# A change to a kernel

A Trainium2 kernel in Tile. Each change is traced through the code before it is run; then its result is given, and at the end why.

## The inputs

From the reference program:

~~~python
D_MODEL = 1024
BATCH = 1
SEQ = 512
DEPTH = 2
N_META = 16
NORM_EPS = 1e-6
CHUNK = 128
CONV_K = 4
N_BRANCH = 4
RWKV_WIDTH = D_MODEL
RWKV_HEAD = 64
RWKV_HEADS = RWKV_WIDTH // RWKV_HEAD
RWKV_W_RANK = 64
RWKV_A_RANK = 64
RWKV_G_RANK = 128
RWKV_V_RANK = 32
RWKV_LN_EPS = 64e-5
SSM_WIDTH = D_MODEL
SSM_HEAD = 64
SSM_HEADS = SSM_WIDTH // SSM_HEAD
SSM_GROUPS = 4
SSM_STATE = 128
RET_HEADS = 8
RET_QK_WIDTH = D_MODEL // 2
RET_V_WIDTH = D_MODEL
RET_QK_HEAD = RET_QK_WIDTH // RET_HEADS
RET_V_HEAD = RET_V_WIDTH // RET_HEADS
ROPE_BASE = 10000.0
LRU_WIDTH = D_MODEL
LRU_BLOCKS = 8
LRU_BLOCK = LRU_WIDTH // LRU_BLOCKS
LRU_C = 8.0
FFN_HIDDEN = -(-8 * D_MODEL // (3 * 256)) * 256
RWKV_SIZES = (RWKV_WIDTH, RWKV_WIDTH, RWKV_WIDTH, RWKV_W_RANK, RWKV_A_RANK, RWKV_G_RANK)
SSM_XBC = SSM_WIDTH + 2 * SSM_GROUPS * SSM_STATE
SSM_SIZES = (SSM_WIDTH, SSM_XBC, SSM_HEADS)
RET_SIZES = (RET_QK_WIDTH, RET_QK_WIDTH, RET_V_WIDTH, RET_V_WIDTH)
~~~

The reference program's inputs, by name, type and shape:

~~~text
x: float32 [1, 512, 1024]
meta: float32 [16, 1024]
norm_mix: float32 [2, 1024]
norm_ffn: float32 [2, 1024]
w_in: float32 [2, 1024, 15632]
rwkv_mu: float32 [2, 3328]
rwkv_w2: float32 [2, 64, 1024]
rwkv_a2: float32 [2, 64, 1024]
rwkv_g2: float32 [2, 128, 1024]
rwkv_vec: float32 [2, 6, 1024]
rwkv_rk: float32 [2, 16, 64]
rwkv_v0: float32 [1, 1024]
rwkv_v1: float32 [1, 1024, 32]
rwkv_v2: float32 [1, 32, 1024]
ssm_conv_w: float32 [2, 4, 2048]
ssm_conv_b: float32 [2, 2048]
ssm_dt_bias: float32 [2, 16]
ssm_a_log: float32 [2, 16]
ssm_d: float32 [2, 16]
ssm_norm: float32 [2, 1024]
lru_conv_w: float32 [2, 4, 1024]
lru_conv_b: float32 [2, 1024]
lru_w_gate: float32 [2, 2, 8, 128, 128]
lru_b_gate: float32 [2, 2, 1024]
lru_lambda: float32 [2, 1024]
w_branch: float32 [2, 4, 1024, 1024]
w_out: float32 [2, 1024, 1024]
w_ffn_in: float32 [2, 1024, 5632]
w_ffn_out: float32 [2, 2816, 1024]
final_norm: float32 [1024]
~~~

## The kernel

This version passes the check below. Parts that the changes do not touch are left out, as marked.

~~~python
import math
from contextlib import ExitStack
import numpy as np
import concourse.bacc as bacc
import concourse.bass as bass
import concourse.tile as tile
from concourse import mybir
from concourse.bass_utils import run_bass_kernel_spmd
F32 = mybir.dt.float32
F32R = mybir.dt.float32r
AF = mybir.ActivationFunctionType
ALU = mybir.AluOpType
PSUM = bass.MemoryType.PSUM
MUL, ADD, SUB, MIN, MAX = ALU.mult, ALU.add, ALU.subtract, ALU.min, ALU.max
DEPTH = 2
D = 1024
NT = 8
T = 528
H2 = 264
META = 16
FH = 2816
NF = FH // 128
C64 = 9
PAD = 48
TP = T + PAD
CL = 88
NC = 6
RWKV0, SSM0, RET0, LRU0, GATE0 = 0, 3328, 6416, 9488, 11536
PCOLS = [
# ... lines 30 to 33 left out
POFF, NPAR = {}, 0
# ... lines 35 to 37 left out
CCOLS = [("ident", 128), ("ones", 128), ("hb", 128), ("cent", 128), ("tri", 128), ("cau", 88),
         ("qdec", 4 * 88), ("kdec", 4 * 88), ("cdec", 4), ("cos", T), ("sin", T)]
COFF, NCST = {}, 0
# ... lines 41 to 43 left out
SOON = 1000
DENSE = 5.4
OTHERS = 8 * (2 * DENSE + 2.6) + DENSE + 4 * (6 * DENSE + 10.4) + 4 * (6 * DENSE + 14.3)
F1, F2, F3 = 48.0, 33.0, 170.0
UV = 2
GK = 2, 3, 3
NCST0 = COFF["qdec"]
def _constants():
    c = np.zeros((128, NCST), np.float32)
    def put(name, a):
        a = np.asarray(a)
        c[: a.shape[0], COFF[name]:COFF[name] + a.shape[1]] = a
# ... lines 56 to 73 left out
    put("cos", np.tile(np.cos(ang), (4, 1)))
    put("sin", np.tile(np.concatenate([-np.sin(ang), np.sin(ang)]), (2, 1)))
    return c
class _Em:
    def __init__(self, ctx, tc, io):
        self.ctx, self.tc, self.nc, self.io = ctx, tc, tc.nc, io
        self.reqs = []
        self.raws, self.nraw = [], 0
        self.wq = None
        self.dq = 0
    def pool(self, name, bufs, space=None, stack=None, side=None):
        kw = {} if space is None else {"space": space}
        if side:
            kw["side"] = side
        return (stack or self.ctx).enter_context(
            self.tc.tile_pool(name=name, bufs=bufs, reuse_waits="tile", **kw))
    def t(self, pool, cols, tag, bufs=None, dt=F32, parts=128):
        shape = [parts] + (list(cols) if isinstance(cols, (list, tuple)) else [cols])
        kw = {} if bufs is None else {"bufs": bufs}
        return pool.tile(shape, dt, tag=tag, name=tag, **kw)
    def soon(self):
        return self.tc.high_priority(offset=SOON)
# ... lines 96 to 111 left out
    def c(self, name, rows=slice(0, 128)):
        w = dict(CCOLS)[name]
        return self.cst[rows, COFF[name]:COFF[name] + w]
    def par(self, name, j=0, n=1, rows=slice(0, 128)):
        o = POFF[name] + j
        return self.pt[rows, o:o + n]
    def load_params(self, l):
        self.pt = self.t(self.cp, NPAR, "par")
        self.nc.sync.dma_start(out=self.pt, in_=self.io["par"][l])
# ... lines 121 to 130 left out
        def ts(out, in_, a, b):
            nc.vector.tensor_scalar(out=out, in0=in_, scalar1=a, scalar2=b, op0=MUL, op1=ADD)
# ... lines 133 to 166 left out
    def load_raw(self):
        raw = self.t(self.wp, [8, 128], "raw", bufs=3)
        self.nc.sync.dma_start(out=raw, in_=self.io["w"][self.nraw])
        self.nraw += 1
        self.raws.append(raw)
    def blocks8(self, reqs):
# ... lines 173 to 176 left out
        self.reqs.extend(reqs + [None] * (8 - len(reqs)))
        hi = self.t(self.wp, [8, 128], "whi", bufs=3, dt=F32R)
        lo = self.t(self.wp, [8, 128], "wlo", bufs=3, dt=F32R)
        n = len(reqs)
        with self.soon():
            nc.scalar.activation(hi[:, :n], raw[:, :n], AF.Copy)
            nc.vector.tensor_tensor(out=lo[:, :n], in0=raw[:, :n], in1=hi[:, :n].bitcast(F32), op=SUB)
        return hi, lo
    def wide(self, n=T):
        ps = self.t(self.psd, [2, 512], "d")
        return ps[:, :, :H2] if n == T else ps[:, 0:1, :n]
    def bank(self, pool):
        return self.t(pool, 512, "s")
    def dense(self, src, c0, X, nk=8, tok=0, n=T, ncol=128):
        nc = self.nc
        name, idx = src
        ps = self.wide(n)
        for k0 in range(0, nk, 8):
            ks = range(k0, min(nk, k0 + 8))
            hi, lo = self.blocks8([(name, idx, k * 128, c0, ncol) for k in ks])
            for k in ks:
                for w, xi in ((hi, 0), (hi, 1), (lo, 0)):
                    xv = v2(X[k][xi][:, tok:tok + n])
                    for h in range(xv.shape[1]):
                        nc.tensor.matmul(ps[:, h], w[:, k - k0], xv[:, h],
                                         start=(k == 0 and w is hi and xi == 0), stop=(k == nk - 1 and w is lo))
        return ps
    def dense_half(self, ws, X, nk, ts):
        ps = self.t(self.psd, [2, 512], "d")[:, 0, :ts.stop - ts.start]
        for k in range(nk):
            hi, lo = ws[k // 8]
            for w, xi in ((hi, 0), (hi, 1), (lo, 0)):
                self.nc.tensor.matmul(ps, w[:, k % 8], X[k][xi][:, ts],
                                      start=(k == 0 and w is hi and xi == 0), stop=(k == nk - 1 and w is lo))
        return ps
    def split(self, x, hpool, htag, ltag, bufs=None, n=T):
        nc = self.nc
        hi = self.t(hpool, T, htag, bufs=bufs, dt=F32R)[:, :n]
        lo = self.t(hpool, T, ltag, bufs=bufs, dt=F32R)[:, :n]
        nc.scalar.activation(hi, x, AF.Copy)
        nc.vector.tensor_tensor(out=lo, in0=x, in1=hi.bitcast(F32), op=SUB)
        return hi, lo
    def halves(self, pool, pairs, use, rows=128):
        n = pairs[0][1].shape[-1]
        w = H2 if n == T else n
        for o in range(0, n, w):
            ps = self.bank(pool)[:rows, :w]
            for i, (lhsT, rhs) in enumerate(pairs):
                self.nc.tensor.matmul(ps, lhsT, rhs[:, o:o + w], start=(i == 0), stop=(i == len(pairs) - 1))
            with self.soon():
                use(ps, slice(o, o + w))
    def norm_begin(self, wname, n):
        self.nw, self.nn, self.nacc = wname, n, None
        self.U = []
    def norm_add(self, j, s, split=True, eng=None):
# ... lines 232 to 234 left out
        if split:
            hi = self.t(self.hp, T, "hh", dt=F32R)[:, :n]
            lo = self.t(self.hp, T, "hl", dt=F32R)[:, :n]
            nc.scalar.activation(hi, s, AF.Copy, scale=self.par(self.nw, j))
            nc.vector.scalar_tensor_tensor(out=lo, in0=s, scalar=self.par(self.nw, j), in1=hi.bitcast(F32),
                                           op0=MUL, op1=SUB)
            self.U.append((hi, lo))
        sq = self.t(self.np, T, "nsq", bufs=3)[:, :n]
        nc.scalar.activation(sq, s, AF.Square)
# ... lines 244 to 246 left out
    def norm_end(self):
        r = self.nr = self.t(self.np, T, "nr")[:, :self.nn]
        with self.soon():
            self.halves(self.psm, [(self.c("ones"), self.nacc)], lambda ps, ts: self.nc.scalar.activation(
                r[:, ts], ps, AF.Ln, bias=self.bias[1e-6], scale=1.0 / D))
            self.nc.scalar.activation(r, r, AF.Exp, scale=-0.5)
    def normed(self, j, s):
        y = self.t(self.np, T, "nhn", bufs=2)[:, :self.nn]
        self.nc.vector.scalar_tensor_tensor(out=y, in0=s, scalar=self.par(self.nw, j), in1=self.nr, op0=MUL, op1=MUL)
        return y
    def conv(self, ps, p, tag, wcol, stride, bcol, j, bufs=None):
        nc = self.nc
        xc = self.t(p, T + 3, tag, bufs=bufs)
        nc.gpsimd.memset(xc[:, T:T + 3], 0.0)
        with self.soon():
            nc.scalar.activation(v2(xc[:, :T]), ps, AF.Identity, bias=self.par(bcol, j),
                                 scale=self.par(wcol, 3 * stride + j))
            for d in (1, 2, 3):
                nc.vector.scalar_tensor_tensor(out=v2(xc[:, d:d + T]), in0=ps,
                                               scalar=self.par(wcol, (3 - d) * stride + j),
                                               in1=v2(xc[:, d:d + T]), op0=MUL, op1=ADD)
        return xc[:, :T]
# ... lines 269 to 274 left out
        ps = self.dense(("w_in", l), LRU0 + j * 128, X)
# ... lines 276 to 308 left out
    def ret_consts(self, p):
        n = NCST - NCST0
        self.rc = self.t(p, n, "rc", bufs=1)
        self.nc.gpsimd.dma_start(out=self.rc, in_=self.io["cst"][:, NCST0:])
    def rcc(self, name, rows=slice(0, 128)):
        o, w = COFF[name] - NCST0, dict(CCOLS)[name]
        return self.rc[rows, o:o + w]
    def rope(self, ps, p, tag, dec, j):
# ... lines 317 to 328 left out
        nc.vector.tensor_tensor(
            out=r.rearrange("p (c x) -> p c x", c=NC), in0=x.rearrange("p (c x) -> p c x", c=NC),
            in1=self.rcc(dec)[:, j * CL:(j + 1) * CL].unsqueeze(1).broadcast_to([128, NC, CL]), op=MUL)
        return r
    def transposes(self, src, use):
        nc = self.nc
        k = src.shape[0]
        for a in range(2):
            ps = self.bank(self.psm)[:CL, :3 * k]
            for c in range(3):
                o = (3 * a + c) * CL
                nc.tensor.transpose(ps[:, c * k:c * k + k], src[:, o:o + CL], self.c("ident")[:k, :k])
            with self.soon():
                use(ps, a)
    def ret(self, l, j, X, p, out):
# ... lines 344 to 366 left out
        def halfview(t, a):
            return t[:, 3 * a:3 * a + 3].rearrange("p c x -> p (c x)")
        self.transposes(kr, lambda ps, a: nc.scalar.activation(halfview(kT, a), ps, AF.Copy))
        vTs, scs = [], []
        for e in range(2):
# ... lines 372 to 376 left out
            for a in range(2):
# ... lines 378 to 382 left out
                with self.soon():
                    nc.vector.tensor_tensor(
                        out=sc[:, a * H2:(a + 1) * H2].rearrange("p (c x) -> p c x", c=3),
                        in0=ps.rearrange("p (c x) -> p c x", c=3),
                        in1=self.c("cau", slice(0, CL)).unsqueeze(1).broadcast_to([CL, 3, CL]), op=MUL)
            scs.append(sc)
            yield 2.2
        R = self.t(p, [NC, 128], "R")
# ... lines 391 to 426 left out
    def group(self, fs, after=False):
        for i, f in enumerate(fs):
            ins = f()
            ins = getattr(ins, "ins", ins)
            if i or after:
                self.tc.add_manual_dep(
                    ins, self.glast.name,
                    mybir.DependencyInfo(mybir.DependencyClass.NoSync, mybir.DependencyReason.DATA),
                    reason="accumulation groups of one bank")
            self.glast = ins
    def ssm_common(self, l, X):
        with ExitStack() as st:
            yield from self._ssm_common(l, X, self.pool("dt", 1, stack=st), self.cp)
    def _ssm_common(self, l, X, p, keep):
        nc = self.nc
        ps = self.dense(("w_in", l), SSM0 + 3072, X, ncol=16)
# ... lines 443 to 460 left out
        self.een = self.t(keep, [16, NC], "een", bufs=1)
        nc.gpsimd.dma_start(out=self.een, in_=end.unsqueeze(0).broadcast_to([128, 16, NC]))
        pt = self.bank(self.psm)
        for i, a in enumerate((ac2, dt)):
# ... lines 465 to 478 left out
    def ssm_xbc(self, l, m, X, p, tag):
        nc = self.nc
        ps = self.dense(("w_in", l), SSM0 + 1024 + m * 128, X)
        xc = self.conv(ps, p, tag, "scw", 16, "scb", m)
        th = self.t(p, T, "M", bufs=3)
        nc.scalar.activation(th, xc, AF.Tanh, scale=0.5)
        nc.vector.scalar_tensor_tensor(out=xc, in0=th, scalar=1.0, in1=xc, op0=ADD, op1=MUL)
        return xc
    def ssm(self, l, g, X, p, out):
# ... lines 488 to 506 left out
        for a in range(2):
# ... lines 508 to 511 left out
            with self.soon():
                nc.vector.scalar_tensor_tensor(
                    out=cbm[:, a * H2:(a + 1) * H2].rearrange("p (c x) -> p c x", c=3),
                    in0=ps.rearrange("p (c x) -> p c x", c=3), scalar=0.25,
                    in1=self.c("cau", slice(0, CL)).unsqueeze(1).broadcast_to([CL, 3, CL]), op0=MUL, op1=MUL)
        BT = self.t(p, [NC, 128], "BT", parts=CL)
        self.transposes(Bs, lambda ps, a: nc.scalar.activation(
            BT[:, 3 * a:3 * a + 3].rearrange("p c x -> p (c x)"), ps, AF.Copy, scale=0.5))
        xdt = self.t(p, [NC, 4, 64], "xdt", parts=CL)
        for e in range(2):
            self.transposes(xs[e], lambda ps, a: nc.vector.tensor_tensor(
                out=xdt[:, 3 * a:3 * a + 3, 2 * e:2 * e + 2, :],
                in0=ps.rearrange("p (c h x) -> p c h x", c=3, h=2),
                in1=self.dtT[:, 3 * a:3 * a + 3, 4 * g + 2 * e:4 * g + 2 * e + 2].unsqueeze(3)
                .broadcast_to([CL, 3, 2, 64]), op=MUL))
        yield 4.0
        S = self.t(p, [NC, 256], "S")
        nc.gpsimd.memset(S[:, 0], 0.0)
        for c in range(NC - 1):
            xde = self.t(p, [4, 64], "xde", bufs=2, parts=CL)
            nc.vector.tensor_tensor(out=xde, in0=xdt[:, c], in1=self.dec[:, c, hs].unsqueeze(2)
                                    .broadcast_to([CL, 4, 64]), op=MUL)
            ps = self.bank(self.psm)[:, :256]
            nc.tensor.matmul(ps, BT[:, c], xde.rearrange("p h x -> p (h x)"), start=True, stop=True)
            with self.soon():
                if c == 0:
                    nc.vector.tensor_copy(S[:, 1], ps)
                else:
                    nc.vector.tensor_tensor(out=S[:, c + 1].rearrange("p (h x) -> p h x", h=4),
                                            in0=S[:, c].rearrange("p (h x) -> p h x", h=4),
                                            in1=self.een[:, hs, c:c + 1].broadcast_to([128, 4, 64]), op=MUL)
                    nc.vector.tensor_tensor(out=S[:, c + 1], in0=S[:, c + 1], in1=ps, op=ADD)
        yield 2.5
        ys = []
        for e in range(2):
# ... lines 547 to 549 left out
            for i in range(2):
                acb = self.t(p, T, "acb")
                nc.gpsimd.dma_start(out=acb, in_=self.acd[h0 + i:h0 + i + 1].broadcast_to([128, T]))
                M = self.t(p, T, "M", bufs=3, parts=CL)
                nc.vector.tensor_tensor(
                    out=M.rearrange("p (c x) -> p c x", c=NC), in0=acb[:CL].rearrange("p (c x) -> p c x", c=NC),
                    in1=self.acT[:, :, h0 + i:h0 + i + 1].broadcast_to([CL, NC, CL]), op=SUB)
                nc.scalar.activation(y[i * 64:i * 64 + 64], acb[i * 64:i * 64 + 64], AF.Exp,
                                     bias=self.bias[math.log(0.5)][i * 64:i * 64 + 64])
                nc.vector.tensor_scalar(out=M, in0=M, scalar1=0.0, scalar2=None, op0=MIN)
                nc.scalar.activation(M, M, AF.Exp)
                nc.vector.tensor_tensor(out=M, in0=M, in1=cbm, op=MUL)
                Ms.append(M)
            for a in range(2):
                ts = slice(a * H2, (a + 1) * H2)
                ps = self.bank(self.psm)[:, :H2]
                for c in range(3 * a, 3 * a + 3):
                    nc.tensor.matmul(ps[:, (c - 3 * a) * CL:(c - 3 * a + 1) * CL], S[:, c, e * 128:e * 128 + 128],
                                     Cs[:, c * CL:(c + 1) * CL], start=True, stop=True)
                with self.soon():
                    nc.vector.tensor_tensor(out=y[:, ts], in0=ps, in1=y[:, ts], op=MUL)
                ps = self.bank(self.psm)[:, :H2]
                for i in range(2):
                    for c in range(3 * a, 3 * a + 3):
                        nc.tensor.matmul(ps[i * 64:i * 64 + 64, (c - 3 * a) * CL:(c - 3 * a + 1) * CL],
                                         xdt[:, c, 2 * e + i], Ms[i][:, c * CL:(c + 1) * CL], start=True, stop=True)
                with self.soon():
                    nc.vector.tensor_tensor(out=y[:, ts], in0=ps, in1=y[:, ts], op=ADD)
            nc.vector.scalar_tensor_tensor(out=y, in0=xs[e], scalar=self.der("dskh", 2 * g + e), in1=y,
                                           op0=MUL, op1=ADD)
            nc.vector.tensor_tensor(out=y, in0=y, in1=zs[e], op=MUL)
            ys.append(y)
            yield 3.0
        sqs = []
        for e in range(2):
            sq = self.t(p, T, "M", bufs=3)
            nc.scalar.activation(sq, ys[e], AF.Square)
            sqs.append((self.c("ones"), sq))
        rs = self.t(p, T, "M", bufs=3)
        self.halves(self.psm, sqs, lambda ps, ts: nc.scalar.activation(
            rs[:, ts], ps, AF.Ln, bias=self.bias[1e-5], scale=1.0 / 1024))
        nc.scalar.activation(rs, rs, AF.Exp, bias=self.bias[math.log(0.5)], scale=-0.5)
        for e in range(2):
            nc.vector.scalar_tensor_tensor(out=ys[e], in0=ys[e], scalar=self.par("snorm", 2 * g + e), in1=rs,
                                           op0=MUL, op1=MUL)
            out.append(self.spill("yb", 2 * g + e, ys[e]))
        yield 1.8
    def shift(self, ps, p, tag, muj, pad, bufs=None):
        nc = self.nc
        r = self.r
        if r is not None:
            y = self.t(self.np, T, "nhn", bufs=2)
            with self.soon():
                nc.vector.tensor_tensor(out=v2(y), in0=ps, in1=v2(r), op=MUL)
            ps = v2(y)
        x = self.t(p, pad + T + 1, tag, bufs=bufs)
        if pad:
            nc.gpsimd.memset(x[:, :pad], 0.0)
        nc.gpsimd.memset(x[:, pad + T:], 0.0)
        with self.soon():
            nc.scalar.activation(v2(x[:, pad:pad + T]), ps, AF.Copy, scale=self.der("omu", muj))
            nc.vector.scalar_tensor_tensor(out=v2(x[:, pad + 1:pad + 1 + T]), in0=ps, scalar=self.par("mu", muj),
                                           in1=v2(x[:, pad + 1:pad + 1 + T]), op0=MUL, op1=ADD)
        return x[:, :pad + T]
    def rwkv_common(self, l, S, p):
        nc = self.nc
        src = ("w_in", l)
        self.m576 = self.t(p, TP, "m576", bufs=1)
        nc.gpsimd.memset(self.m576, 1.0)
        nc.gpsimd.memset(self.m576.rearrange("p (c x) -> p c x", c=C64)[:, :, 0:1], 0.0)
        self.X, self.r = self.U, self.nr
        self.wdad = self.shift(self.dense(src, RWKV0 + 3072, self.X), p, "wdad", 24, 0, bufs=1)
        self.sg = self.shift(self.dense(src, RWKV0 + 3200, self.X), p, "sg", 25, 0, bufs=1)
        nc.scalar.activation(self.wdad[:64], self.wdad[:64], AF.Tanh)
        nc.scalar.activation(self.sg, self.sg, AF.Tanh, scale=0.5)
        nc.vector.tensor_scalar(out=self.sg, in0=self.sg, scalar1=0.5, scalar2=0.5, op0=MUL, op1=ADD)
        def normed():
            self.X = [self.split(self.normed(j, S[j]), self.hp, "hh", "hl") for j in range(NT)]
            self.r = None
        self.then = normed
        if l == 0:
            self.vfd = [self.tc.dram_tile([128, T], F32, name=f"vf{j}") for j in range(NT)]
            return
        self.vod = [self.tc.dram_tile([128, T], F32, name=f"vo{j}") for j in range(NT)]
        v1 = self.t(p, TP + 1, "k")[:, :NT * 32].rearrange("p (j x) -> p j x", j=NT)
        nc.gpsimd.dma_start(out=v1, in_=self.io["v1"])
        acc = [self.bank(self.psr)[:32, :H2] for _ in range(2)]
        for j in range(NT):
            if j == UV:
                normed()
            v = self.shift(self.dense(src, RWKV0 + 2048 + j * 128, self.X), p, "v", 16 + j, PAD)
            nc.gpsimd.dma_start(out=self.vod[j], in_=v[:, PAD:])
            for h in range(2):
                nc.tensor.matmul(acc[h], v1[:, j], v[:, PAD + h * H2:PAD + (h + 1) * H2], start=(j == 0),
                                 stop=(j == NT - 1))
        self.t32 = self.t(p, T, "t32", bufs=1, parts=32)
        for h in range(2):
            nc.scalar.activation(self.t32[:, h * H2:(h + 1) * H2], acc[h], AF.Copy)
    def rwkv_front(self, l, j, p, q):
        nc = self.nc
        m = self.psm
        src = ("w_in", l)
        V = slice(PAD, TP)
        sw = self.t(p, [2, 128], "sw")
        nc.gpsimd.dma_start(out=sw, in_=self.io["rsw"][l, j, :, :2])
        g2 = self.t(p, 128, "g2", bufs=2)
        nc.gpsimd.dma_start(out=g2, in_=self.io["rsw"][l, j, :, 2])
        k = self.shift(self.dense(src, RWKV0 + 1024 + j * 128, self.X), p, "k", 8 + j, PAD)
        if self.r is not None:
            self.then()
        lam = self.t(p, TP, "lam")
        nc.gpsimd.memset(lam[:, :PAD], 0.0)
        lv = lam[:, V]
        self.halves(m, [(sw[0:64, 0], self.wdad[0:64])], lambda ps, ts: nc.scalar.activation(
            lv[:, ts], ps, AF.Tanh, bias=self.der("hw0", j), scale=0.5))
        al = 0.5 * math.exp(-0.5)
        nc.vector.tensor_scalar(out=lam[:, V], in0=lam[:, V], scalar1=al, scalar2=al, op0=MUL, op1=ADD)
        ech = self.t(p, TP, "ech")
        nc.vector.tensor_tensor_scan(out=ech, data0=self.m576, data1=lam, initial=0.0, op0=MUL, op1=ADD)
        E = self.t(q, [C64, 65], "E")
        nc.gpsimd.memset(E[:, :, 0:1], 1.0)
        ech3 = ech.rearrange("p (c x) -> p c x", c=C64)
        nc.scalar.activation(E[:, :, 1:], ech3, AF.Exp, scale=-1.0)
        Pc = self.t(q, C64, "Pc", bufs=2)
        nc.gpsimd.tensor_copy(Pc, E[:, :, 64])
        nc.scalar.activation(ech, ech, AF.Exp, bias=self.bias[math.log(0.5)])
        tha = self.t(p, T, "tha")
        self.halves(m, [(sw[64:128, 0], self.wdad[64:128])], lambda ps, ts: nc.scalar.activation(
            tha[:, ts], ps, AF.Tanh, bias=self.der("na0", j), scale=-0.5))
        kk = self.t(p, TP, "kkn")
        nc.scalar.activation(kk, k, AF.Copy, scale=self.par("kk", j))
        tmp = self.t(p, T, "rtmp")
        nc.scalar.activation(tmp, kk[:, V], AF.Square)
        n2 = self.t(p, TP + 1, "r")[:, :T]
        self.halves(m, [(self.c("hb"), tmp)], lambda ps, ts: nc.vector.tensor_scalar(
            out=n2[:, ts], in0=ps, scalar1=1e-24, scalar2=None, op0=MAX))
        nc.scalar.activation(tmp, n2, AF.Ln)
        nc.scalar.activation(tmp, tmp, AF.Exp, scale=-0.5)
        nc.vector.tensor_tensor(out=kk[:, V], in0=kk[:, V], in1=tmp, op=MUL)
        nc.vector.tensor_scalar(out=tmp, in0=tha, scalar1=self.der("kas", j), scalar2=self.der("kab", j),
                                op0=MUL, op1=ADD)
        nc.vector.tensor_tensor(out=k[:, V], in0=k[:, V], in1=tmp, op=MUL)
        b2 = lam
        nc.gpsimd.memset(b2[:, :PAD], 0.0)
        nc.vector.scalar_tensor_tensor(out=b2[:, V], in0=tha, scalar=-1.0, in1=kk[:, V], op0=ADD, op1=MUL)
        AR = self.t(q, [C64, 3, 64], "AR", bufs=2)
        bk = self.t(q, [C64, 3, 64], "bk")
        def c3(x):
            return x.rearrange("p (c x) -> p c x", c=C64)
        lo, hi = slice(0, 64), slice(64, 128)
        for rows, s in ((lo, 0), (hi, 2)):
            nc.vector.tensor_tensor(out=AR[rows, :, s], in0=c3(kk)[rows], in1=E[rows, :, :64], op=MUL)
            nc.vector.tensor_tensor(out=bk[rows, :, s], in0=c3(b2)[rows], in1=ech3[rows], op=MUL)
        nc.vector.tensor_tensor(out=bk[:, :, 1], in0=c3(k), in1=ech3, op=MUL)
        r = self.shift(self.dense(src, RWKV0 + j * 128, self.X), p, "r", j, PAD)
        nc.vector.tensor_tensor(out=AR[:, :, 1], in0=c3(r), in1=E[:, :, 1:], op=MUL)
        nc.vector.scalar_tensor_tensor(out=tmp, in0=r[:, V], scalar=self.par("rk", j), in1=k[:, V], op0=MUL, op1=MUL)
        if l == 0:
            v = self.shift(self.dense(src, RWKV0 + 2048 + j * 128, self.X), p, "v", 16 + j, PAD)
            nc.gpsimd.dma_start(out=self.vfd[j], in_=v[:, V])
        else:
            v = self.t(p, TP + 1, "v")[:, :TP]
            nc.gpsimd.memset(v[:, :PAD], 0.0)
            nc.gpsimd.dma_start(out=v[:, V], in_=self.vod[j])
            vd = self.t(p, TP + 1, "r")[:, :T]
            nc.gpsimd.dma_start(out=vd, in_=self.vfd[j])
            thv = tha
            self.halves(m, [(sw[0:32, 1], self.t32)], lambda ps, ts: nc.scalar.activation(
                thv[:, ts], ps, AF.Tanh, bias=self.der("hv0", j), scale=0.5))
            nc.vector.tensor_tensor(out=vd, in0=vd, in1=v[:, V], op=SUB)
            nc.vector.scalar_tensor_tensor(out=vd, in0=thv, scalar=1.0, in1=vd, op0=ADD, op1=MUL)
            nc.vector.scalar_tensor_tensor(out=v[:, V], in0=vd, scalar=0.5, in1=v[:, V], op0=MUL, op1=ADD)
        bv = self.t(q, T, "bv", bufs=2)
        vv = v[:, V]
        self.halves(m, [(self.c("hb"), tmp)], lambda ps, ts: nc.vector.scalar_tensor_tensor(
            out=bv[:, ts], in0=ps, scalar=0.5, in1=vv[:, ts], op0=MUL, op1=MUL))
        return g2, AR, bk, Pc, v, bv
    def rwkv_inverse(self, l, j, fr, p, q):
        nc = self.nc
        g2, AR, bk, P, v, bv = fr
        lo, hi = slice(0, 64), slice(64, 128)
        Xm = self.t(q, [C64, 64], "Xm")
        MR = self.t(q, [C64, 2, 64], "MR")
        strict = self.c("tri")[:, :64].unsqueeze(1)
        incl = self.c("tri")[:, 64:].unsqueeze(1)
        blocks = [slice(b, b + 32) for b in range(0, 128, 32)]
        for c0 in range(0, C64, 3):
            cs = slice(c0, c0 + 3)
            for own, opp, h in ((lo, hi, 0), (hi, lo, 1)):
                ps = self.bank(self.psr)[:, :384].rearrange("p (c s x) -> p c s x", c=3, s=2)
                for c in range(c0, c0 + 3):
                    nc.tensor.matmul(ps[:, c - c0], bk[own, c, h:h + 2].rearrange("p s x -> p (s x)"),
                                     AR[own, c, h:h + 2], start=True, stop=True)
                b0, b1 = blocks[2 * h:2 * h + 2]
                nc.vector.tensor_tensor(out=Xm[b1, cs, :32], in0=ps[b1, :, h, 32:],
                                        in1=strict[b1, :, 32:].broadcast_to([32, 3, 32]), op=MUL)
                nc.vector.tensor_tensor(out=Xm[b0, cs], in0=ps[b0, :, h], in1=strict[b0].broadcast_to([32, 3, 64]),
                                        op=MUL)
                nc.vector.tensor_tensor(out=MR[:, cs, h], in0=ps[:, :, 1 - h], in1=incl.broadcast_to([128, 3, 64]),
                                        op=MUL)
                nc.vector.tensor_tensor(out=AR[opp, cs, 2 * h], in0=ps[opp, :, h],
                                        in1=strict[opp].broadcast_to([64, 3, 64]), op=MUL)
        BK = self.t(q, [C64, 2, 64], "BK")
        for c0, n in ((0, 5), (5, 4)):
            for rows, h in ((lo, 0), (hi, 1)):
                ps = self.bank(self.psr).rearrange("p (c x) -> p c x", c=8)
                for c in range(c0, c0 + n):
                    nc.tensor.transpose(ps[:, c - c0], bk[rows, c, h:h + 2].rearrange("p s x -> p (s x)"),
                                        self.c("ident", rows)[:, rows])
                nc.scalar.activation(BK[:, c0:c0 + n, h], ps[:, :n], AF.Copy)
        SU = self.t(q, [C64, 2, 64], "SU")
        nc.gpsimd.memset(SU[lo, 0, 0], 0.0)
        nc.gpsimd.memset(SU[hi, 0, 1], 0.0)
        for c0 in range(0, C64, 8):
            n = min(8, C64 - c0)
            ps = self.bank(self.psr).rearrange("p (c x) -> p c x", c=8)
            for c in range(c0, c0 + n):
                for rows, opp in ((lo, hi), (hi, lo)):
                    nc.tensor.matmul(ps[opp, c - c0], v[rows, c * 64:c * 64 + 64], self.c("cent", rows)[:, rows],
                                     start=True, stop=True)
            nc.scalar.activation(SU[hi, c0:c0 + n, 0], ps[hi, :n], AF.Copy)
            nc.scalar.activation(SU[lo, c0:c0 + n, 1], ps[lo, :n], AF.Copy)
        i = self.ninv
        self.ninv += 1
        xd = self.tc.dram_tile([C64, 128, 32], F32, name=f"xd{i}")
        nd = self.tc.dram_tile([C64, 128, 32], F32, name=f"nd{i}")
        nc.gpsimd.dma_start(out=xd.rearrange("c r t -> r c t"), in_=Xm[:, :, :32])
        nl = 4 * C64
        Xl = self.t(q, 1056, "Xl", parts=nl)
        Nl = self.t(q, 2 * TP, "NS", parts=nl)
        nc.gpsimd.dma_start(out=Xl[:, :1024], in_=xd.rearrange("c (g i) t -> (c g) (i t)", g=4))
        nc.gpsimd.memset(Nl[:, :1024], 0.0)
        nc.gpsimd.memset(Nl[:, :1024:33], 1.0)
        X3, N3 = (x[:, :1024].rearrange("p (i t) -> p i t", i=32) for x in (Xl, Nl))
        for a in range(31, 0, -1):
            w = 32 - a
            pr = self.t(q, 288, "sm", bufs=2, parts=nl)[:, :a * w].rearrange("p (i t) -> p i t", i=a)
            nc.vector.tensor_tensor(out=pr, in0=X3[:, :a, a:a + 1].broadcast_to([nl, a, w]),
                                    in1=N3[:, a:a + 1, a:].broadcast_to([nl, a, w]), op=MUL)
            nc.vector.tensor_tensor(out=N3[:, :a, a:], in0=N3[:, :a, a:], in1=pr, op=ADD)
        nc.gpsimd.dma_start(out=nd.rearrange("c (g i) t -> (c g) (i t)", g=4), in_=Nl[:, :1024])
        NS = self.t(q, 2 * TP, "NS").rearrange("p (a c x) -> p a c x", a=2, c=C64)
        for h in range(2):
            b0, b1 = blocks[2 * h:2 * h + 2]
            nc.gpsimd.memset(NS[b1, 0, :, :32], 0.0)
            nc.gpsimd.dma_start(out=NS[b0, 0, :, :32], in_=nd[:, b0].rearrange("c r t -> r c t"))
            nc.gpsimd.dma_start(out=NS[b1, 0, :, 32:], in_=nd[:, b1].rearrange("c r t -> r c t"))
        return Xm, MR, BK, SU, NS
    def rwkv_back(self, l, j, fr, iv, p, q):
        nc = self.nc
        g2, AR, bk, P, v, bv = fr
        Xm, MR, BK, SU, NS = iv
        lo, hi = slice(0, 64), slice(64, 128)
        blocks = [slice(b, b + 32) for b in range(0, 128, 32)]
        N, S = NS[:, 0], NS[:, 1]
        NTr, G1 = (self.t(q, [C64, 32], "sm", bufs=2) for _ in range(2))
        nc.vector.transpose(NTr, N[:, :, :32])
        def bank():
            return self.bank(self.psr)[:, :C64 * 32].rearrange("p (c x) -> p c x", c=C64)
        ps = bank()
        for h in range(2):
            b0, b1 = blocks[2 * h:2 * h + 2]
            for c in range(C64):
                nc.tensor.matmul(ps[b1, c], Xm[b0, c, 32:], NTr[b0, c], start=True, stop=True)
            nc.scalar.activation(G1[b1], ps[b1], AF.Copy)
        ps = bank()
        for h in range(2):
            b0, b1 = blocks[2 * h:2 * h + 2]
            for c in range(C64):
                nc.tensor.matmul(ps[b0, c], G1[b1, c], N[b1, c, 32:], start=True, stop=True)
            nc.scalar.activation(N[b0, :, 32:], ps[b0], AF.Copy)
        nc.gpsimd.memset(S[:, 0], 0.0)
        halves = ((lo, 0, 0), (hi, 1, 2))
        for c in range(C64):
            ps = self.bank(self.psr)[:, :64]
            self.group([lambda rows=rows, h=h, s=s: nc.tensor.matmul(ps[rows], AR[:, c, s], SU[:, c, h], start=True, stop=True)
                        for rows, h, s in halves[::-1]])
            G = self.t(q, 64, "G", bufs=2)
            nc.vector.tensor_copy(G, ps)
            ps = self.bank(self.psr)[:, :64]
            for rows, h, s in halves:
                nc.tensor.matmul(ps[rows], N[rows, c], G[rows], start=True, stop=True)
            nc.vector.tensor_copy(SU[lo, c, 0], ps[lo])
            nc.vector.tensor_copy(SU[hi, c, 1], ps[hi])
            if c == C64 - 1:
                break
            Pc = P[:, c:c + 1]
            if c:
                PS_ = self.t(q, 64, "PS_", bufs=2)
                nc.gpsimd.tensor_scalar(out=PS_, in0=S[:, c], scalar1=Pc, scalar2=None, op0=MUL)
            ps = self.bank(self.psr)[:, :64]
            self.group([lambda rows=rows, h=h, s=s: nc.tensor.matmul(ps[rows], BK[:, c, h], SU[:, c, h], start=True, stop=True)
                        for rows, h, s in halves[::-1]])
            for rows, h in ((lo, 0), (hi, 1)):
                if c:
                    nc.vector.scalar_tensor_tensor(out=SU[rows, c + 1, h], in0=ps[rows], scalar=Pc[rows],
                                                   in1=PS_[rows], op0=MUL, op1=ADD)
                else:
                    nc.vector.tensor_scalar(out=SU[rows, c + 1, h], in0=ps[rows], scalar1=Pc[rows], scalar2=None,
                                            op0=MUL)
                nc.gpsimd.tensor_copy(S[rows, c + 1], SU[rows, c + 1, h])
        y = self.t(p, T, "wy")
        y2 = self.t(p, T, "wy2")
        for c0, c1 in ((0, 8), (8, 9)):
            ps = self.bank(self.psr)
            for rows, h, s in halves:
                for c in range(c0, c1):
                    o = ps[rows, (c - c0) * 64:(c - c0) * 64 + 64]
                    fs = [lambda: nc.tensor.matmul(o, SU[:, c, h], MR[:, c, h], start=(c == 0), stop=True)]
                    if c:
                        fs.insert(0, lambda: nc.tensor.matmul(o, S[rows, c], AR[rows, c, 1], start=True, stop=False))
                    self.group(fs, after=c > c0)
            a = max(c0 * 64, PAD)
            src = ps[:, a - c0 * 64:(c1 - c0) * 64]
            nc.vector.tensor_copy(y[:, a - PAD:c1 * 64 - PAD], src)
            nc.scalar.activation(y2[:, a - PAD:c1 * 64 - PAD], src, AF.Square)
        return y, y2, bv, g2
    def rwkv_finish(self, j, back):
        nc = self.nc
        y, y2, bv, g2 = back
        self.halves(self.psr, [(self.c("hb"), y2)], lambda ps, ts: nc.scalar.activation(
            y2[:, ts], ps, AF.Ln, bias=self.bias[64e-5], scale=1.0 / 64))
        nc.scalar.activation(y2, y2, AF.Exp, scale=-0.5)
        nc.vector.tensor_tensor(out=y, in0=y, in1=y2, op=MUL)
        nc.vector.scalar_tensor_tensor(out=y, in0=y, scalar=self.par("lnw", j), in1=bv, op0=MUL, op1=ADD)
        self.halves(self.psr, [(g2, self.sg)], lambda ps, ts: nc.vector.scalar_tensor_tensor(
            out=y[:, ts], in0=y[:, ts], scalar=self.par("lnb", j), in1=ps, op0=ADD, op1=MUL))
        return y
    def spill(self, name, j, y):
        d = self.tc.dram_tile([128, y.shape[-1]], F32, name=f"{name}{self.l}_{j}")
        self.nc.gpsimd.dma_start(out=d, in_=y)
        return d
    def gate(self, l, b, m, X, tp, tok, n):
        nc = self.nc
        pg = self.dense(("w_in", l), GATE0 + b * D + m * 128, X, tok=tok, n=n)
        th = self.t(tp, T, "gth")[:, :n]
        with self.soon():
            nc.scalar.activation(v2(th), pg, AF.Tanh, scale=0.5)
            return self.spill(f"g{b}", m, th)
    def branch(self, l, b, Yd, Gd, X, M, tp, yp, tok, n):
        nc = self.nc
        Y = []
        for d in Yd:
            y = self.t(yp, T, "yraw", bufs=3)[:, :n]
            nc.gpsimd.dma_start(out=y, in_=d[:, tok:])
            Y.append(self.split(y, yp, "yh", "yl", n=n))
        for m in range(NT):
            th = self.t(tp, T, "gth")[:, :n]
            if Gd[m] is not None:
                nc.gpsimd.dma_start(out=th, in_=Gd[m])
            else:
                pg = self.dense(("w_in", l), GATE0 + b * D + m * 128, X, tok=tok, n=n)
                nc.scalar.activation(v2(th), pg, AF.Tanh, scale=0.5)
            pz = self.dense(("w_branch", (l, b)), m * 128, Y, n=n)
            if M[m] is None:
                M[m] = self.t(self.ap, T, "acc")[:, :n]
                nc.vector.scalar_tensor_tensor(out=v2(M[m]), in0=v2(th), scalar=1.0, in1=pz, op0=ADD, op1=MUL)
            else:
                nc.vector.scalar_tensor_tensor(out=v2(th), in0=v2(th), scalar=1.0, in1=pz, op0=ADD, op1=MUL)
                nc.vector.tensor_tensor(out=M[m], in0=M[m], in1=th, op=ADD)
            yield
    def others(self, l, X, G, tg, tok, n, YB, YC, YD):
        gates = iter([(b, m) for b in (3, 2, 0, 1) for m in range(NT)])
        def gate(k):
            for _ in range(k):
                b, m = next(gates, (None, None))
                if b is not None:
                    G[b][m] = self.gate(l, b, m, X, tg, tok, n)
                    yield DENSE
        def pool(name):
            self.st2.close()
            self.st2 = ExitStack()
            self.p2 = self.pool(name, 1, stack=self.st2)
        self.st2 = ExitStack()
        pool("lru")
        for j in range(8):
            yield from self.lru(l, j, X, self.p2, YD)
            yield from gate(GK[0])
        self.st2.close()
        yield from self.ssm_common(l, X)
        pool("ret")
        self.ret_consts(self.p2)
        for j in range(4):
            yield from self.ret(l, j, X, self.p2, YC)
            yield from gate(GK[1])
        pool("ssm")
        for g in range(4):
            yield from self.ssm(l, g, X, self.p2, YB)
            yield from gate(GK[2])
    def layer(self, l, S, sst, sd):
        nc = self.nc
        self.l = l
        last = l == DEPTH - 1
        tok = META if last else 0
        n = T - tok
        YA, YB, YC, YD = [], [], [], []
        G = [[None] * NT for _ in range(4)]
        with ExitStack() as st:
            p = self.pool("rwkvp", 1, stack=st, side="right")
            q = self.pool("rwkvq", 1, stack=st, side="right")
            self.rwkv_common(l, S, p)
            fr = self.rwkv_front(l, 0, p, q)
            X = self.X
            sst.close()
            gst = ExitStack()
            tg = self.pool("gates", 1, stack=gst)
            work = self.others(l, X, G, tg, tok, n, YB, YC, YD)
            left, slots = OTHERS + DENSE * min(32, 8 * GK[0] + 4 * GK[1] + 4 * GK[2]), [w for _ in range(NT) for w in (F1, F2)]
            slots[-1] = F3
            def fill():
                nonlocal left
                goal = left * (1 - slots[0] / sum(slots)) if slots else -1e9
                del slots[:1]
                while left > goal:
                    c = next(work, None)
                    if c is None:
                        break
                    left -= c
            for j in range(NT):
                iv = self.rwkv_inverse(l, j, fr, p, q)
                fill()
                bk = self.rwkv_back(l, j, fr, iv, p, q)
                YA.append(self.spill("ya", j, self.rwkv_finish(j, bk)))
                if j + 1 < NT:
                    fr = self.rwkv_front(l, j + 1, p, q)
                fill()
        fill()
        self.st2.close()
        gst.close()
        M = [None] * NT
        yst = ExitStack()
        yp = self.pool("y", 8, stack=yst, side="right")
        tp = self.pool("gate", 3, stack=yst, side="right")
        self.ap = self.pool("acc", 8, stack=yst, side="right")
        for b, y in ((3, YD), (2, YC)):
            for _ in self.branch(l, b, y, G[b], X, M, tp, yp, tok, n):
                pass
        for b, y in ((0, YA), (1, YB)):
            for _ in self.branch(l, b, y, G[b], X, M, tp, yp, tok, n):
                pass
        MX = [self.split(M[m], self.hp, "hh", "hl", n=n) for m in range(NT)]
        yst.close()
        S2 = []
        sst = self.stream()
        with ExitStack() as st:
            p = self.pool("res", 3, stack=st)
            self.norm_begin("nffn", n)
            for m in range(NT):
                s = self.t(p, T, "sold")[:, :n]
                nc.gpsimd.dma_start(out=s, in_=sd[m][:, tok:])
                ps = self.dense(("w_out", l), m * 128, MX, n=n)
                o = self.t(self.sp, T, "acc")[:, :n]
                with self.soon():
                    nc.vector.scalar_tensor_tensor(out=v2(o), in0=ps, scalar=0.5, in1=v2(s), op0=MUL, op1=ADD)
                S2.append(o)
                self.norm_add(m, o)
            self.norm_end()
        with ExitStack() as st:
            p = self.pool("ffn", 22, stack=st)
            X, r = self.U, self.nr
            Fx = []
            for f in range(NF):
                pg = self.dense(("w_ffn_in", l), f * 128, X, n=n)
                g = self.t(p, T, "fg", bufs=2)[:, :n]
                th = self.t(p, T, "fth", bufs=2)[:, :n]
                nc.vector.tensor_tensor(out=v2(g), in0=pg, in1=v2(r), op=MUL)
                nc.scalar.activation(th, g, AF.Tanh, scale=0.5)
                nc.vector.scalar_tensor_tensor(out=th, in0=th, scalar=1.0, in1=g, op0=ADD, op1=MUL)
                nc.gpsimd.tensor_tensor(out=th, in0=th, in1=r, op=MUL)
                pu = self.dense(("w_ffn_in", l), FH + f * 128, X, n=n)
                nc.vector.tensor_tensor(out=v2(th), in0=pu, in1=v2(th), op=MUL)
                Fx.append(self.split(th, p, "fh", "fl", n=n))
            if last:
                self.norm_begin("fnorm", n)
            else:
                self.load_params(l + 1)
                self.derive_params()
                self.norm_begin("nmix", n)
            for m in range(NT):
                if last and m == NT - 1:
                    self.finish(l, Fx, S2, n)
                    break
                ps = self.dense(("w_ffn_out", l), m * 128, Fx, nk=NF, n=n)
                with self.soon():
                    nc.vector.scalar_tensor_tensor(out=v2(S2[m]), in0=ps, scalar=0.5, in1=v2(S2[m]),
                                                   op0=MUL, op1=ADD)
                self.norm_add(m, S2[m], split=not last)
                if not last:
                    nc.gpsimd.dma_start(out=self.sd1[m], in_=S2[m])
            if not last:
                self.norm_end()
        return S2, sst
    def finish(self, l, Fx, S2, n):
        nc = self.nc
        j, w = NT - 1, n // 2
        ws = [self.blocks8([("w_ffn_out", l, k * 128, j * 128, 128) for k in range(k0, min(NF, k0 + 8))])
              for k0 in range(0, NF, 8)]
        tss = [slice(h * w, (h + 1) * w) for h in range(2)]
        pss = [self.dense_half(ws, Fx, NF, ts) for ts in tss]
        pool = (0, 2, 4)
        for i in pool:
            nc.gpsimd.tensor_scalar(out=S2[i], in0=S2[i], scalar1=self.par(self.nw, i), scalar2=None, op0=MUL)
        for ts, ps in zip(tss, pss):
# ... lines 1053 to 1070 left out
    def stream(self):
        sst = ExitStack()
        self.sp = self.pool("s", 8, stack=sst)
        self.np = self.pool("norm", 1, stack=sst)
        return sst
    def trunk(self):
# ... lines 1077 to 1079 left out
        S = []
# ... lines 1081 to 1099 left out
def v2(ap):
    return ap.rearrange("p (h t) -> p h t", h=2 if ap.shape[-1] == T else 1)
NBLK = DEPTH * (122 * 8 + 8 + 256 + 64 + 44 * 8 + 24 * 8)
def _params(a):
    par = np.zeros((DEPTH, 128, NPAR), np.float32)
    def put(l, name, v):
        v = v.reshape(-1, 128).T
        par[l, :, POFF[name]:POFF[name] + v.shape[1]] = v
# ... lines 1108 to 1128 left out
def _pack(a, reqs):
    w = np.zeros((NBLK // 8, 128, 8, 128), np.float32)
    for i, r in enumerate(reqs):
        if r is not None:
            name, idx, k0, c0, n = r
            w[i // 8, :, i % 8, :n] = a[name][idx][k0:k0 + 128, c0:c0 + n]
    return w
def kernel(**inputs):
# ... lines 1137 to 1152 left out
    io = {k: nc.dram_tensor(k, v.shape, F32, kind="ExternalInput").ap() for k, v in arrays.items()}
    io["w"] = nc.dram_tensor("w", (NBLK // 8, 128, 8, 128), F32, kind="ExternalInput").ap()
    io["out"] = nc.dram_tensor("out", (NT, 128, T - META), F32, kind="ExternalOutput").ap()
# ... lines 1156 to 1165 left out
~~~

## The check

Each version is built for the chip and then run in the instruction-level simulator with its race detector on. The run must end, and the outputs must be finite and agree with the reference within bounds. A version can fail by a data race, a semaphore race, a deadlock, NaN or inf, wrong values, a read of memory that it has not written, or a refusal by the build. The simulator fills memory that was never written with NaN and refuses most reads of bytes that still belong to an earlier tile. Tile gives a tile its slot at its first write; tiles of one tag take their slots in the order in which the code first writes them, while other ready work may be reordered; a deadlock over slots is found when the kernel is built. The race detector takes semaphore waits and drains, with what follows from them, as order. Queue order serves between TensorE's matmuls and transposes, except in the row-tile case below; on another engine it does not order a compute instruction's write after an earlier compute instruction's read, whatever the distance. It also counts as data races, when nothing orders them, two engines on one PSUM bank and 32-partition quadrant, reads included; two matmuls from different row tiles of one tiling mode into one bank and quadrant; and two Pool instructions in which different Q7 cores both read or both write the same 16 partitions, the cores being counted from each operand's start partition. A wait on an engine's compute instruction covers its earlier compute instructions. Most reads of SBUF or PSUM bytes last written under another tensor's name are refused, padding included.

## Change 1, to the kernel above

~~~diff
--- before.py
+++ after.py
@@ -749,6 +749,9 @@
                                         op=MUL)
                 nc.vector.tensor_tensor(out=AR[opp, cs, 2 * h], in0=ps[opp, :, h],
                                         in1=strict[opp].broadcast_to([64, 3, 64]), op=MUL)
+        for rows, h in ((lo, 0), (hi, 1)):
+            b = bk[rows, :, h:h + 2].rearrange("p c s x -> p c (s x)")
+            nc.gpsimd.tensor_tensor(out=b, in0=b, in1=P[rows].unsqueeze(2).broadcast_to([64, C64, 128]), op=MUL)
         BK = self.t(q, [C64, 2, 64], "BK")
         for c0, n in ((0, 5), (5, 4)):
             for rows, h in ((lo, 0), (hi, 1)):
@@ -833,20 +836,15 @@
             nc.vector.tensor_copy(SU[hi, c, 1], ps[hi])
             if c == C64 - 1:
                 break
-            Pc = P[:, c:c + 1]
-            if c:
-                PS_ = self.t(q, 64, "PS_", bufs=2)
-                nc.gpsimd.tensor_scalar(out=PS_, in0=S[:, c], scalar1=Pc, scalar2=None, op0=MUL)
             ps = self.bank(self.psr)[:, :64]
             self.group([lambda rows=rows, h=h, s=s: nc.tensor.matmul(ps[rows], BK[:, c, h], SU[:, c, h], start=True, stop=True)
                         for rows, h, s in halves[::-1]])
             for rows, h in ((lo, 0), (hi, 1)):
                 if c:
-                    nc.vector.scalar_tensor_tensor(out=SU[rows, c + 1, h], in0=ps[rows], scalar=Pc[rows],
-                                                   in1=PS_[rows], op0=MUL, op1=ADD)
+                    nc.vector.scalar_tensor_tensor(out=SU[rows, c + 1, h], in0=S[rows, c], scalar=P[rows, c:c + 1],
+                                                   in1=ps[rows], op0=MUL, op1=ADD)
                 else:
-                    nc.vector.tensor_scalar(out=SU[rows, c + 1, h], in0=ps[rows], scalar1=Pc[rows], scalar2=None,
-                                            op0=MUL)
+                    nc.vector.tensor_copy(SU[rows, c + 1, h], ps[rows])
                 nc.gpsimd.tensor_copy(S[rows, c + 1], SU[rows, c + 1, h])
         y = self.t(p, T, "wy")
         y2 = self.t(p, T, "wy2")
~~~

### Trace

1. The hunks in diff order.
   - Hunk 1, in `rwkv_inverse`: two Pool multiplies between the loop that fills `Xm`, `MR`, `AR` and the transposes that fill `BK`. They rewrite `bk[rows, :, h:h + 2]` (tag "bk", pool q, one slot) in place and read `P` (tag "Pc", two slots).
   - Hunk 2, in `rwkv_back`: removes the `Pc` slice, the tile `PS_` and its Pool multiply. The update for c > 0 becomes `S*P + ps` with in0 `S[rows, c]`, a [64,1] scalar `P[rows, c:c + 1]` and in1 `ps[rows]`. The c == 0 update becomes a plain copy. No PSUM bank, tag or size is added.

2. Algebra of the update. Before, c > 0 gave `ps*Pc + PS_` with `PS_ = S[:, c]*Pc`, so the new state was P·(S + ps). `ps[rows]` is `BK[:, c, h]` transposed times `SU[:, c, h]`; its 64 output partitions are the 64 columns of `BK[:, c, h]`. These columns come from `nc.tensor.transpose(ps[:, c - c0], bk[rows, c, h:h + 2]...)`, where partition k of `bk` becomes column k. Multiplying partition k of `bk[rows, c]` by `P[k, c]` therefore multiplies output partition k by the same number. The new value is P·S + (P·ps), identical apart from rounding. Scalar index: the chunk is c in both, because hunk 1 broadcasts `P[rows]` ([64, 9]) along the inner 128.

3. First, middle and last trips. At c = 0 the old code gave ps·P with no state; the new `tensor_copy(SU[rows, 1, h], ps[rows])` gives the scaled ps. At c = 4 the lo half reads `S[0:64, 4]` and `P[0:64, 4:5]`, writing `SU[0:64, 5, 0]`; the hi half uses 64:128 and h = 1. At c = 8 the loop breaks before the update, so P of chunk 8 scales a `BK` column block that nothing reads. No use of unscaled `BK` remains: its only matmul reader is this group.

4. Does any reader of `bk` need the unscaled value? The readers are `nc.tensor.matmul(ps[:, c - c0], bk[own, c, h:h + 2]...)`, which stands before hunk 1 in program order, and the transposes, which stand after. `rwkv_back` unpacks `bk` but never uses it. The write after the matmul reads is a write-after-read between PE and Pool on one tile. Such an access is ordered through the tile's access history with a semaphore, and the transposes wait on the Pool writes the same way.

5. Coverage of the scaled slices. h = 0 takes lo slots 0:2 and h = 1 takes hi slots 1:3. `rwkv_front` writes `bk[rows, :, s]` with (lo, 0), (hi, 2), and `bk[:, :, 1]` for all rows. Each of the 9 chunks and 64 columns is written, so no NaN is read; lo slot 2 and hi slot 0 stay untouched. `P` is the fourth member of `fr`, the tile filled by `nc.gpsimd.tensor_copy(Pc, E[:, :, 64])`, full [128, 9].

6. Legality of the Pool instruction. Strides of `bk[rows, :, h:h+2]` are 192 per chunk, 64 per s, 1 per x, so (s x) merges to a run of 128: shape [64, 9, 128]. `P[rows].unsqueeze(2).broadcast_to([64, C64, 128])` matches. All operands are SBUF F32, so the rule that GpSimd cannot reach PSUM is not met. In place, each element is read and written at the same address by the same lane. The names `P`, `lo`, `hi` are set at the top of the function, and the loop name `b` hides nothing later.

7. Q7 cores, counted from the start partition. For rows = hi, core 0 handles partitions 64–79; for lo it handles 0–15. The two multiplies touch disjoint partitions. Who else on Pool touches the same bytes? `Pc` is written by a full-height copy, where core 4 handles 64–79, and then core 0 reads them in the hi multiply. The Trainium skill's GPSIMD engine page says consecutive Pool instructions are no barrier between cores and a semaphore wait is needed for such a read. Is there one? It is a tracked read-after-write on a tile. A second path exists where the order is as printed: `nc.gpsimd.memset(b2[:, :PAD], 0.0)` follows the copy on Pool, the Vector writes of `bk` read `b2`, and the multiply follows those writes.
   Both-read case: the old `PS_` multiply read `P[:, c]` at full height with core 4 on 64–79, which would have differed from the new hi read. That instruction is removed, so the new multiplies are the only printed Pool readers of `P`.
   Both-write case, for `bk` alone: Pool wrote `bk` nowhere before, and the next j writes it with the same core assignment; Pool writes of other tiles on these partitions are not covered by this.

8. Pool neighbours in the chain. `nc.gpsimd.tensor_copy(S[rows, c + 1], SU[rows, c + 1, h])` stays, with start 0 for lo and start 64 for hi, and a given partition always meets the same core. The removed multiply carried the wait of Pool on its own hi copies and the wait of Vector on `PS_`. What replaces them? Vector now reads `S[rows, c]` directly, and for c ≥ 1 that column was written by the copy of trip c−1: a read-after-write across engines on tile `NS`, tracked. Each column of `S` is written once in the loop, so no later write chases the read. `S[:, 0]` is memset but no longer read by the update; at c = 0 the copy skips it, and the y matmuls skip it by `if c`.

9. Overwriting `SU`. At trip c+1, `nc.vector.tensor_copy(SU[lo, c, 0], ps[lo])` overwrites the state which the Pool copy must have read first. Is that still ordered without the `PS_` wait? Pool's read and Vector's later write hit the same bytes of tile `SU`, so a write-after-read wait belongs to this pair itself, independent of `PS_`. The removed wait carried nothing that these bytes depended on alone.

10. The new Vector operands. `S[hi, c]` and the scalar `P[hi, c:c+1]` start at partition 64; `ps[hi]` starts at 64 in PSUM. One tensor input comes from PSUM, one from SBUF. The Vector engine page's hang needs two SBUF tensor inputs in different quadrants; here there is one. The copy at c = 0 moves F32 out of PSUM to SBUF.

11. Slots. "bk" has one slot, taken next by the front of j+1, after the transposes. "Pc" has two; its last readers are the Vector updates of `rwkv_back`, as before, plus the earlier Pool reads. "NS" passes from `NS` to the next `Nl`; the readers of `S` now include Vector, and the release depends on every accessor. "PS_" vanishes, which frees space. No new wait points backward in program order, so no cycle over slots forms.

12. Range. `ech` before its exponent grows by at most 2·0.303 per step, 64 steps about 39, so 1/P is below 1e17 and P above 1e-17. The products are in normal fp32 range, and the scaled `BK` is smaller than before. Relative rounding changes by one multiply.

13. Weighing. The left-out lines (`ssm`, `ret`, `lru`) run beside this code but do not name `bk` or `P`. The riskiest new access is the hi multiply's read of `P[64:128]` by other cores than those that wrote it. It is closed by the tracked dependence on `nc.gpsimd.tensor_copy(Pc, E[:, :, 64])`. The forecast is that the version should pass.

Verdict before the run: it passes the check (chance of passing: 89 in 100).

### Result

The version passed the check.

## Why change 1 passed

A near version read memory that it had not written, or went out of bounds:

~~~text
RuntimeError: Attempt to read data for sbuf tensor bk_509 (id: 99) accessed memory that's partially uninitialized
~~~

From that version to this one:

~~~diff
--- before.py
+++ after.py
@@ -750,6 +750,7 @@
                 nc.vector.tensor_tensor(out=AR[opp, cs, 2 * h], in0=ps[opp, :, h],
                                         in1=strict[opp].broadcast_to([64, 3, 64]), op=MUL)
-        nc.gpsimd.tensor_tensor(out=bk.rearrange("p c s x -> p c (s x)"), in0=bk.rearrange("p c s x -> p c (s x)"),
-                                in1=P.unsqueeze(2).broadcast_to([128, C64, 192]), op=MUL)
+        for rows, h in ((lo, 0), (hi, 1)):
+            b = bk[rows, :, h:h + 2].rearrange("p c s x -> p c (s x)")
+            nc.gpsimd.tensor_tensor(out=b, in0=b, in1=P[rows].unsqueeze(2).broadcast_to([64, C64, 128]), op=MUL)
         BK = self.t(q, [C64, 2, 64], "BK")
         for c0, n in ((0, 5), (5, 4)):
~~~

The change could most easily break on which parts of `bk` the new Pool multiply reads. `rwkv_front` writes `bk[rows, :, s]` for `(lo, 0)` and `(hi, 2)`, and `bk[:, :, 1]` on all rows. Slot 2 of partitions 0–63 and slot 0 of partitions 64–127 are therefore never written.

The passing version slices `bk[rows, :, h:h + 2]`: slots 0:2 for lo, 1:3 for hi. That is exactly the written part, and exactly what the transposes read.

The near version multiplied `bk.rearrange("p c s x -> p c (s x)")` over all 128 partitions and all 192 columns of each chunk, so it also read the two unwritten blocks. Its message names this tile: "sbuf tensor bk_509 ... partially uninitialized". The deciding rule, that most reads of unwritten memory are refused, this multiply's among them, comes from the check and the message; the extent of the writes comes from the code.

The arithmetic holds too. `P` scales partition k of `bk`, which becomes column k of `BK` and then output partition k of `ps`, so `S*P + ps` equals the old `ps*P + S*P` apart from rounding. At c = 0 the copy takes the already scaled `ps`. The unscaled matmul reads of `bk` come earlier in program order, so the overwrite falls on the right side of them.

On a chip. No chip run of this version is shown, and a pass in the simulator leaves that open.

The trace in hindsight. The forecast was right. Step 5 decided it: "lo slot 2 and hi slot 0 stay untouched" is the boundary the near version crossed.

Step 8 is false in saying `S[:, 0]` is "no longer read by the update": the old read stood under `if c:`, so it never read column 0 either.

Step 13 says the left-out lines "do not name `bk` or `P`", which rests on lines not printed.

Steps 7 and 9 left the Pool cores and the `SU` overwrite to tracked dependences; the clean run agrees in the simulator. A version that keeps the full-height `PS_` reader is not run, so whether its removal mattered stays open.

To carry over. When a whole-tile operation is added over a tile filled by partition and slot, list the blocks its writers fill and check that the new read stays inside them, even if the unwritten blocks are never used afterwards.
